# A change to a kernel

A Trainium2 kernel in raw Bass. Each change is traced through the code before it is run; then its result is given, and at the end why.

## The inputs

From the reference program:

~~~python
D_MODEL = 1024
BATCH = 1
SEQ = 512
DEPTH = 1
MIX_WIDTH = D_MODEL
CONV_WIDTH = MIX_WIDTH // 2
CONV_GROUPS = 8
CONV_K = 3
MLSTM_HEADS = 4
MLSTM_V_DIM = (MIX_WIDTH - CONV_WIDTH) // MLSTM_HEADS
MLSTM_QK_DIM = MLSTM_V_DIM // 2
CHUNK = 128
D_FF = 2816
FFN_RESIDUAL_SCALE = 0.5
EPS = 1e-6
NEG_INF = -1e30
IN_SIZES = (CONV_WIDTH, CONV_WIDTH, CONV_WIDTH,
            MLSTM_HEADS * MLSTM_QK_DIM, MLSTM_HEADS * MLSTM_QK_DIM,
            MLSTM_HEADS * MLSTM_V_DIM, MLSTM_HEADS * MLSTM_V_DIM,
            2 * MLSTM_HEADS, 2 * MLSTM_HEADS)
W_IN_COLS = sum(IN_SIZES)
N_HEADS = 16
HEAD_DIM = D_MODEL // N_HEADS
D_ATTN = N_HEADS * HEAD_DIM
BLOCK_Q = 128
SB_SCALE = HEAD_DIM ** -0.5
POOL_WINDOWS = (2, 4, 8, 16)
N_POOL_GROUPS = len(POOL_WINDOWS)
D_POOL = D_MODEL
POOL_GROUP_DIM = D_POOL // N_POOL_GROUPS
SPLITS = (D_ATTN, D_ATTN, D_ATTN, D_ATTN, D_POOL, D_POOL, D_MODEL, D_MODEL)
IN_COLS = sum(SPLITS)
_drawn_inputs = setup_inputs
def setup_inputs(seed=0):
    out = dict(first_inputs(seed))
    for name, value in second_inputs(seed + 1).items():
        if name != "x":
            out[name + "_2"] = value
    return out
def setup_inputs(seed=0):
    import zlib
    import numpy as np
    out = dict(_drawn_inputs(seed))
    spreads = {}
    factors = {'conv_b': 4.475,
     'gate_i_bias': 8.0,
     'mlstm_norm': 3.189,
     'norm_ffn2_post': 3.614,
     'norm_gain_2': 8.0,
     'b_ada_2': 8.0,
     'pool_scale_2': 8.0}
    for name, (base, spread) in spreads.items():
        noise = np.random.default_rng([zlib.crc32(name.encode()), seed]).standard_normal(out[name].shape)
        drawn = base * np.exp(spread * noise) if base else spread * noise
        out[name] = __import__('jax').numpy.asarray(drawn.astype(out[name].dtype))
    for name, factor in factors.items():
        out[name] = (out[name] * factor).astype(out[name].dtype)
    return out
~~~

## The kernel

This version passes the check below. Parts that the changes do not touch are left out, as marked.

~~~python
import concourse.bass as bass
from concourse import mybir
from contextlib import ExitStack
fp32 = mybir.dt.float32
f32r = mybir.dt.float32r
bf16 = mybir.dt.bfloat16
ALU = mybir.AluOpType
ACT = mybir.ActivationFunctionType
AX = mybir.AxisListType
P = 128
T = 512
TB = T // P
D = 1024
KD = D // P
FF = 2816
KF = FF // P
SLOT = 2048
CB = SLOT // KD
# ... lines 19 to 22 left out
DK = 64
DV = 128
CONV = 512
QO, KO, VO, OO, GO = 3 * CONV, 3 * CONV + 256, 3 * CONV + 512, 3 * CONV + 1024, 3 * CONV + 1536
PAIRS = 8
WINDOWS = (2, 4, 8, 16)
ZSCALE = 0.125
NFI = 2 * FF // CB
NFO = KF // 2
# ... lines 32 to 37 left out
S_ATT = S_F2O + NFO
S_POOL = S_ATT + 2 * PAIRS
S_FIN = S_POOL + 9
S_OUT = S_FIN + 16
# ... lines 42 to 62 left out
for _, _, during in MIXER:
    for k in sorted(during):
        for step in during[k]:
            if step[0] in ("S", "cols", "bc", "vt", "hy"):
# ... lines 67 to 84 stand in the diff
        if self.i is not None:
            at = self.i * self.per + at
        instruction.then_inc(self.sem, 1)
        self.engine.wait_ge(self.sem, at)
def program(nc, a, out):
    with ExitStack() as ctx:
        keep = ctx
        def sb(name, shape, dt=fp32, where=None):
            return (where or keep).enter_context(nc.sbuf_tensor(name, shape, dt))
# ... lines 94 to 96 left out
        ah = sb("ah", [P, KD, T], f32r)
        al = sb("al", [P, KD, T], f32r)
# ... lines 99 to 107 left out
        ident = sb("ident", [P, P])
# ... lines 109 to 162 left out
        frow, brow, crow = E[0:64, 0, 2, :], E[0:64, 0, 3, :], E[0:64, 1, 0, :]
        with ExitStack() as phase:
            gah = sb("gah", [P, KD, T], f32r, where=phase)
            gal = sb("gal", [P, KD, T], f32r, where=phase)
# ... lines 167 to 182 stand in the diff
            with ExitStack() as inner:
                zb = sb("zb", [P, KD, T], where=inner)
                uS = sb("uS", [P, 2, T], where=inner)
                p1 = sb("p1", [P, 2, T], where=inner)
            mg = sb("mg", [P, KD, T], where=phase)
            sm = sb("sm", [P, 2, T], where=phase)
            sn = sb("sn", [P, 2, T], where=phase)
        sb2, m1, p2, m2, sz = tt, tt, sq, sq, h7
        ps = ctx.enter_context(nc.psum_tensor("ps", [P, 8, T], fp32))
        raw_full = [sem(f"raw_full{i}") for i in range(2)]
        hi_done, lo_done = sem("hi_done"), sem("lo_done")
        slot_used = sem("slot_used")
# ... lines 195 to 204 left out
        rhi_done, rlo_done = sem("rhi_done"), sem("rlo_done")
# ... lines 206 to 216 left out
        q_mm, sig_done, w_done, t_mm, thi_done, tlo_done = sem("q_mm"), sem("sig_done"), sem("w_done"), sem("t_mm"), sem("thi_done"), sem("tlo_done")
        v_mm, vhi_done, vlo_done, pv_mm, ga_done, gah_done, gal_done = sem("v_mm"), sem("vhi_done"), sem("vlo_done"), sem("pv_mm"), sem("ga_done"), sem("gah_done"), sem("gal_done")
        qe_done, ke_done, ve_done, sz_done, zs_done = sem("qe_done"), sem("ke_done"), sem("ve_done"), sem("sz_done"), sem("zs_done")
        u_in, zsig, zb_done, d_done, dhi_done, dlo_done = sem("u_in"), sem("zsig"), sem("zb_done"), sem("d_done"), sem("dhi_done"), sem("dlo_done")
        pw_mm, yb_t, ybh_done, ybl_done = sem("pw_mm"), sem("yb_t"), sem("ybh_done"), sem("ybl_done")
        sm_done, m_done, mg_done = sem("sm_done"), sem("m_done"), sem("mg_done")
# ... lines 223 to 240 left out
        W1I, W1O = wview("w_ffn1_in"), wview("w_ffn1_out")
        W2I, W2O = wview("w_ffn2_in"), wview("w_ffn2_out")
        WMI, WMO = wview("w_mix_in"), wview("w_mix_out")
        WHI, WHO = wview("w_in_2"), wview("w_out_2")
# ... lines 245 to 250 stand in the diff
            for b in range(TB):
                sp.dma_start(xtok[:, b, :], a["x"][0, b * P:(b + 1) * P, :]).then_inc(x_in, 16)
            def load(n, source):
                w = raw[n % 2][:, :].rearrange("p (k c) -> p k c", k=source.shape[1])
                sp.dma_start(w, source).then_inc(raw_full[n % 2], 16)
            def load_two(n, left, right):
                w = raw[n % 2][:, :].rearrange("p (k c) -> p k c", k=KD)
# ... lines 258 to 266 stand in the diff
                with sp.Fori(0, NFO // 2) as i:
                    chunk = [sp.snap(i * 4), sp.snap(i * 4 + 2)]
                    for j in range(2):
                        sp.wait_ge(lo_done, i * 2 + (base_out + j - 1))
                        load(base_out + j, w_out[:, bass.ds(chunk[j], 2), :])
                sp.wait_ge(lo_done, base_out + NFO - 2)
                load(base_out + NFO - 1, w_out[:, 2 * (NFO - 1):2 * NFO, :])
            ffn(S_F1I, W1I, S_F1O, W1O)
            for j, (p, kind, _) in enumerate(MIXER):
                n = S_MIX + j
                sp.wait_ge(lo_done, n - 1)
# ... lines 278 to 282 left out
            for j in range(4):
                sp.wait_ge(lo_done, S_MO + j - 1)
                load(S_MO + j, WMO[:, 2 * MIX_OUT[j]:2 * MIX_OUT[j] + 2, :])
            ffn(S_F2I, W2I, S_F2O, W2O)
            with sp.Fori(0, PAIRS) as p:
                at = [sp.snap(p * P + m * D) for m in range(4)]
                for j in range(2):
                    sp.wait_ge(lo_done, p * 2 + (S_ATT + j - 1))
                    load_two(S_ATT + j, WHI[:, :, bass.ds(at[2 * j], P)], WHI[:, :, bass.ds(at[2 * j + 1], P)])
            for j, (kind, g) in enumerate(POOL_ORDER):
                sp.wait_ge(lo_done, S_POOL + j - 1)
# ... lines 294 to 298 left out
            sp.wait_ge(lo_done, S_POOL + 7)
            load(S_POOL + 8, PWV)
            with sp.Fori(1, 5) as c:
                at = [sp.snap(c * CB + (c0 - CB)) for c0 in (6 * D, 0, 7 * D, 0)]
                for j, w in enumerate((WHI, WBA, WHI, WBB)):
                    sp.wait_ge(lo_done, c * 4 + (S_FIN + j - 5))
                    load(S_FIN + j, w[:, :, bass.ds(at[j], CB)])
            for j in range(4):
                sp.wait_ge(lo_done, S_OUT + j - 1)
# ... lines 308 to 310 left out
            sp.wait_ge(ota_done, 3)
            sp.wait_ge(otv_done, 5)
            for c in half:
                sp.dma_start(view[:, :, c], outS[:, :, c]).then_inc(out_done, 16)
            sp.wait_ge(out_done, 16 * 2)
# ... lines 316 to 320 left out
        def _(pool):
            chain = Chain(pool, pool_self)
# ... lines 323 to 342 left out
            with pool.Fori(0, 3 * KD) as j:
# ... lines 344 to 348 left out
                chain.link(nc.gpsimd.tensor_tensor(ada_raw[:, 0:4, :], ada_raw[:, 0:4, :], ada_raw[:, 4:8, :], ALU.add))
                chain.link(nc.gpsimd.tensor_tensor(ada_raw[:, 0:2, :], ada_raw[:, 0:2, :], ada_raw[:, 2:4, :], ALU.add))
# ... lines 351 to 353 left out
            chain.leave(3 * KD)
            pool.wait_ge(slot_used, S_MIX)
            nc.gpsimd.memset(gh[:].bitcast(fp32), 0.0)
            nc.gpsimd.memset(ux[:, :, 0:1], 0.0)
            nc.gpsimd.memset(ux[:, :, T + 1:T + 2], 0.0)
            nc.gpsimd.memset(gl[:].bitcast(fp32), 0.0).then_inc(gpad, 1)
# ... lines 360 to 366 stand in the diff
            reader = pf_dve if what in DVE_EVAC else pf_act
            evacuated[p, what] = reader, 1 + sum(r is reader for r, _ in evacuated.values())
        R_F1, R_MO, R_F2, R_OUT = 0, NFO, NFO + 4, 2 * NFO + 4
        def whole(o, last, j):
            return (bank_done, 7 * o + j + 1) if j < 7 else (slot_used, last + 1)
# ... lines 372 to 377 left out
        def _(act):
            chain = Chain(act, act_self)
            at = 0
            for name, rows in vectors:
                act.dma_start(par_rows[at:at + rows, :], flat(a[name]).rearrange("(r p) -> r p", p=P)).then_inc(par_in, 16)
# ... lines 383 to 390 left out
            def hi(n, i=0):
                step = landed[n] - landed[n - 2] if n >= 2 else 16
                act.wait_ge(raw_full[n % 2], i * step + landed[n])
                if n >= 2:
                    act.wait_ge(slot_used, i * 2 + (n - 1))
                nc.scalar.activation(wh[n % 2][:], raw[n % 2][:], ACT.Copy).then_inc(hi_done, 1)
# ... lines 397 to 430 left out
            def ffn(f, stage, base_in, base_out):
                def unit(j, i=0):
# ... lines 433 to 476 left out
            def mixer_step(kind, *step):
# ... lines 478 to 515 left out
                elif kind == "split":
                    unit = MIX_OUT[step[0]]
# ... lines 518 to 520 left out
            for n, (p, what, during) in enumerate(MIXER):
# ... lines 522 to 533 left out
                elif what == "o":
                    nc.scalar.activation(sgo[:, 2 * p:2 * p + 2, :], ps[:, b:b + 2, :], ACT.Sigmoid).then_inc(pf_act, 1)
                elif what == "cg":
                    if p:
                        act.wait_ge(*evacuated[0, "hc"])
                    nc.scalar.activation(cgS[:], ps[:, b:b + 2, :], ACT.Copy).then_inc(pf_act, 1)
            act.wait_ge(y_done, 4)
            nc.scalar.activation(ah[:, 0:2, :], yT[:, 6:8, :], ACT.Copy).then_inc(rhi_done, 1)
            hi(S_MO + 1)
            act.wait_ge(*evacuated[1, "bg"])
            nc.scalar.activation(ah[:, 2:4, :], yT[:, 2:4, :], ACT.Copy).then_inc(rhi_done, 1)
# ... lines 545 to 556 left out
            def att_step(step, r):
                kind, h = step[0], step[1] if len(step) > 1 else 0
                if kind == "Q":
                    i = step[2]
                    idx, n = 4 * h + i, (i + 1) * P
                    act.wait_ge(q_mm, r * 8 + (idx + 1))
                    act.wait_ge(w_done, r * 8 + max(idx - 1, 0))
                    nc.scalar.activation(g1[:, idx % 2, 0:n], ps[:, 4 + idx % 2, 0:n], ACT.Sigmoid, scale=-1.0)
                    nc.scalar.activation(be[:, idx % 2, 0:n], ps[:, 4 + idx % 2, 0:n], ACT.Sigmoid).then_inc(sig_done, 1)
                elif kind == "V":
                    act.wait_ge(v_mm, r + 1)
                    act.wait_ge(pv_mm, r * 2)
                    bank = ps[:, 6, :].rearrange("p (b d) -> p b d", d=P)
                    for e in range(2):
                        last = nc.scalar.activation(vph[:, e, :, DK * e:DK * e + DK], bank[:, :, DK * e:DK * e + DK], ACT.Copy)
                    last.then_inc(vhi_done, 1)
                elif kind == "T":
                    i = step[2]
                    idx = 4 * h + i
                    act.wait_ge(t_mm, r * 8 + (idx + 1))
                    act.wait_ge(pv_mm, r * 2 + h)
                    nc.scalar.activation(wTh[:, 0:i + 1, i * P:(i + 1) * P],
                                         ps[:, 6, 0:(i + 1) * P].rearrange("p (b t) -> p b t", t=P), ACT.Copy).then_inc(thi_done, 1)
            def att_out(r):
# ... lines 581 to 609 stand in the diff
                        act.wait_ge(w_done, 8 * PAIRS)
                    else:
                        act.wait_ge(d_done, g)
                    nc.scalar.activation(uS[:], ps[:, b:b + 2, :], ACT.Copy).then_inc(u_in, 1)
                else:
                    act.wait_ge(zb_done, g)
                    nc.scalar.activation(sb2[:], ps[:, b:b + 2, :], ACT.Sigmoid).then_inc(zsig, 1)
            def pool_hi(g):
                act.wait_ge(d_done, g + 1)
                source = p1 if g in (1, 3) else p2
# ... lines 620 to 625 stand in the diff
                    att_out(PAIRS - 1)
# ... lines 627 to 641 stand in the diff
                    act.wait_ge(slot_used, c * 4 + (n + 1))
# ... lines 643 to 656 stand in the diff
            squares(7, lambda j, k: act.wait_ge(x_ready, 8 * 4 + j + 1))
            root(7)
            act.wait_ge(rstd_done, 8)
            for n in OUT_ACT:
                act.wait_ge(ot_mm, n + 1)
                k = OUT_ORDER[n]
                for b in range(TB):
                    last = nc.scalar.activation(outS[:, b, k * P:(k + 1) * P], ps[:, k, b * P:(b + 1) * P], ACT.Copy, scale=r4[:, b:b + 1])
                last.then_inc(ota_done, 1)
        @block.vector
        def _(dve):
            chain = Chain(dve, dve_self)
            def lo(n, i=0):
                dve.wait_ge(hi_done, i * 2 + (n + 1))
                nc.vector.tensor_tensor(wl[n % 2][:], raw[n % 2][:], wh[n % 2][:].bitcast(fp32), ALU.subtract).then_inc(lo_done, 1)
            def variance(stage, bank, spread=True):
# ... lines 673 to 676 left out
                if spread:
                    nc.vector.tensor_tensor(diag[:], ident[:].unsqueeze(1).to_broadcast([P, TB, P]),
                                            r4[:].unsqueeze(2).to_broadcast([P, TB, P]), ALU.mult).then_inc(diag_done, 1)
                    dve.wait_ge(rb_done, stage + 1)
            def pre_norm(stage, pre, gain, shift=False):
                variance(stage, 4)
                def scaled(j):
# ... lines 684 to 686 left out
                    nc.vector.scalar_tensor_tensor(tt[:, j % 2, :], xT[:, k, :], gain(k), ps[:, 4, :], ALU.mult, ALU.mult).then_inc(t_done, 1)
                scaled(0)
                for j, k in enumerate(ORDER):
# ... lines 690 to 692 left out
                    if shift:
                        nc.vector.scalar_tensor_tensor(al[:, k, :], tt[:, j % 2, :], mod[:, k:k + 1], ah[:, k, :].bitcast(fp32),
                                                       ALU.add, ALU.subtract).then_inc(a_ready, 1)
                    else:
                        nc.vector.tensor_tensor(al[:, k, :], tt[:, j % 2, :], ah[:, k, :].bitcast(fp32), ALU.subtract).then_inc(a_ready, 1)
            def scaled_lo(j, pre, gain):
                k = ORDER[j]
                dve.wait_ge(ah_done, 8 * pre + j + 1)
                nc.vector.scalar_tensor_tensor(al[:, k, :], xT[:, k, :], pcol(gain, k), ah[:, k, :].bitcast(fp32),
                                               ALU.mult, ALU.subtract).then_inc(a_ready, 1)
# ... lines 703 to 724 left out
            def ffn(f, stage, base_in, base_out):
                r2 = rstd[:].unsqueeze(1).to_broadcast([P, 2, T])
                def unit(j, i=0):
# ... lines 728 to 730 left out
                def pair(i, units=()):
# ... lines 732 to 738 left out
                    gate = ps[:, 6:8, :] if isinstance(i, int) and i == 0 else ps[:, 0:2, :]
# ... lines 740 to 780 left out
            def mixer_step(kind, *step):
# ... lines 782 to 815 left out
                elif kind == "mm":
# ... lines 817 to 820 left out
                    each = d4[:].unsqueeze(2).to_broadcast([P, TB, DV])
# ... lines 822 to 851 left out
                elif kind == "split":
                    unit = MIX_OUT[step[0]]
                    dve.wait_ge(rhi_done, R_MO + step[0] + 1)
                    nc.vector.tensor_tensor(yl[:, step[0], :, :], yT[:, 2 * unit:2 * unit + 2, :], yh[:, step[0], :, :].bitcast(fp32),
                                            ALU.subtract).then_inc(rlo_done, 1)
            for n, (p, what, during) in enumerate(MIXER):
# ... lines 858 to 863 left out
                if what == "hc":
                    dve.wait_ge(slot_used, S_MIX + n + 1)
                    dve.wait_ge(*evacuated[p, "cg"])
                    nc.vector.tensor_tensor(ux[:, :, 1:T + 1], cgS[:], ps[:, b:b + 2, :], ALU.mult).then_inc(pf_dve, 1)
# ... lines 868 to 876 left out
                elif what == "bg":
                    dve.wait_ge(slot_used, S_MIX + n + 1)
                    nc.vector.tensor_tensor(yT[:, 2 * p:2 * p + 2, :], ct[:], ps[:, b:b + 2, :], ALU.mult).then_inc(pf_dve, 1)
            for j in range(2):
                unit = MIX_OUT[2 + j]
                dve.wait_ge(rhi_done, R_MO + j + 3)
                nc.vector.tensor_tensor(al[:, 2 * j:2 * j + 2, :], yT[:, 2 * unit:2 * unit + 2, :], ah[:, 2 * j:2 * j + 2, :].bitcast(fp32),
                                        ALU.subtract).then_inc(rlo_done, 1)
# ... lines 885 to 888 left out
            lo(S_F2I + 1)
            ffn(1, 4, S_F2I, S_F2O)
            post_norm(5, 2, S_ATT - 1, "norm_ffn2_post", 0.5, 3)
            pre_norm(6, 3, lambda k: gmod[:, k:k + 1], shift=True)
            lo(S_ATT + 1)
            dve.wait_ge(att_init, 1)
            def att_step(step, r):
                kind, h = step[0], step[1] if len(step) > 1 else 0
                if kind == "Q":
# ... lines 898 to 907 stand in the diff
                    for e in range(2):
                        cols = slice(DK * e, DK * e + DK)
                        last = nc.vector.tensor_tensor(vpl[:, e, :, cols], bank[:, :, cols], vph[:, e, :, cols].bitcast(fp32), ALU.subtract)
                    last.then_inc(vlo_done, 1)
                elif kind == "T":
                    i = step[2]
                    idx = 4 * h + i
                    dve.wait_ge(thi_done, r * 8 + (idx + 1))
                    place = (slice(None), slice(0, i + 1), slice(i * P, (i + 1) * P))
                    nc.vector.tensor_tensor(wTl[place], ps[:, 6, 0:(i + 1) * P].rearrange("p (b t) -> p b t", t=P),
                                            wTh[place].bitcast(fp32), ALU.subtract).then_inc(tlo_done, 1)
            def att_out(r):
                one = slice(r, r + 1) if isinstance(r, int) else bass.ds(r, 1)
                dve.wait_ge(pv_mm, r * 2 + 2)
                dve.wait_ge(gah_done, r)
# ... lines 923 to 947 stand in the diff
                if g:
                    dve.wait_ge(dlo_done, g)
                w = WINDOWS[g]
                source, target, reach = uS, p1, 1
                while reach < w:
                    nc.vector.tensor_copy(target[:, :, 0:reach], source[:, :, 0:reach])
                    chain.link(nc.vector.tensor_tensor(target[:, :, reach:T], source[:, :, reach:T], source[:, :, 0:T - reach], ALU.add))
                    source, target, reach = target, (p2 if target is p1 else p1), 2 * reach
                chain.link(nc.vector.tensor_tensor(target[:, :, 0:w], source[:, :, 0:w],
                                                   invc[:, g, 0:w].unsqueeze(1).to_broadcast([P, 2, w]), ALU.mult))
                nc.vector.tensor_tensor(target[:, :, 0:w], target[:, :, 0:w], uS[:, :, 0:w], ALU.subtract)
                nc.vector.scalar_tensor_tensor(target[:, :, w:T], source[:, :, w:T], 1.0 / w, uS[:, :, w:T],
                                               ALU.mult, ALU.subtract).then_inc(d_done, 1)
                dve.wait_ge(dhi_done, g + 1)
                nc.vector.tensor_tensor(dl[:, 2 * g:2 * g + 2, :], target[:], dh[:, 2 * g:2 * g + 2, :].bitcast(fp32),
# ... lines 963 to 974 stand in the diff
                    att_out(PAIRS - 1)
# ... lines 976 to 985 stand in the diff
                else:
                    dve.wait_ge(slot_used, S_FIN)
                part = p1 if g % 2 == 0 else p2
# ... lines 989 to 991 left out
                for c in range(2):
                    last = nc.vector.scalar_tensor_tensor(part[:, c, :], ps[:, 2 * (g % 2) + c, :], pcol("pool_scale_2", 2 * g + c),
                                                          zb[:, 2 * g + c, :], ALU.mult, ALU.mult)
                last.then_inc(yb_t, 1)
                dve.wait_ge(ybh_done, g + 1)
# ... lines 997 to 1003 stand in the diff
                    nc.vector.tensor_tensor(wl[n % 2][:], raw[n % 2][:], wh[n % 2][:].bitcast(fp32), ALU.subtract).then_inc(lo_done, 1)
                    if j == 1:
                        dve.wait_ge(sm_done, c * 2 + 1)
# ... lines 1007 to 1022 stand in the diff
                k = ORDER[j]
                dve.wait_ge(x_ready, 8 * 4 + j + 1)
                if j >= 3:
                    dve.wait_ge(ot_mm, j - 2)
                target = h7[:] if k == 7 else tt[:, j % 2, :]
                nc.vector.tensor_scalar(target, xT[:, k, :], pcol("final_gain_2", k), None, ALU.mult).then_inc(t_done, 1)
            for j, k in enumerate(ORDER):
                dve.wait_ge(*whole(3, S_END - 1, j))
                nc.vector.scalar_tensor_tensor(xT[:, k, :], ps[:, k, :], mod[:, 16 + k:17 + k], xT[:, k, :], ALU.mult, ALU.add).then_inc(x_ready, 1)
# ... lines 1032 to 1035 left out
            for n in OUT_DVE:
                dve.wait_ge(ot_mm, n + 1)
                k = OUT_ORDER[n]
                nc.vector.tensor_tensor(outS[:, :, k * P:(k + 1) * P], ps[:, k, :].rearrange("p (b d) -> p b d", d=P),
                                        r4[:].unsqueeze(2).to_broadcast([P, TB, P]), ALU.mult).then_inc(otv_done, 1)
        @block.tensor
        def _(pe):
# ... lines 1043 to 1046 left out
            def in_slot(n, i, banks, moving, steps=None, ready=None, each=2):
                pe.wait_ge(lo_done, i * each + (n + 1))
                for j, k in enumerate(ORDER):
                    if steps:
                        steps(j)
                    if ready is not None:
                        pe.wait_ge(a_ready, 8 * ready + j + 1)
                    for c in range(2):
                        at = slice(k * CB + c * P, k * CB + (c + 1) * P)
                        last = three(ps[:, banks + c, :], (wh[n % 2][:, at], wl[n % 2][:, at]),
                                     (moving[0][:, k, :], moving[1][:, k, :]), j == 0, j == KD - 1)
                last.then_inc(slot_used, 1)
            def out_slot(n, i, moving, ready, first=False, blocks=range(KD), before=None):
                pe.wait_ge(lo_done, i * 2 + (n + 1))
                pe.wait_ge(rlo_done, ready)
                for kk in range(2):
                    for c in blocks:
                        if kk == 0 and before:
                            before(c)
                        at = slice(kk * D + c * P, kk * D + (c + 1) * P)
                        end = three(ps[:, c, :], (wh[n % 2][:, at], wl[n % 2][:, at]), (moving[0][:, kk, :], moving[1][:, kk, :]),
                                    first and kk == 0, False)
                end.then_inc(slot_used, 1)
            def last_slot(n, moving, ready, o, stage, before=None, whole_bank=None):
                pe.wait_ge(lo_done, n + 1)
                pe.wait_ge(rlo_done, ready)
                for j, c in enumerate(ORDER):
                    for kk in range(2):
                        at = slice(kk * D + c * P, kk * D + (c + 1) * P)
                        end = three(ps[:, c, :], (wh[n % 2][:, at], wl[n % 2][:, at]), (moving[0][:, kk, :], moving[1][:, kk, :]),
# ... lines 1077 to 1100 left out
            def ffn(f, pre, stage, base_in, base_out, o):
                def pair(i):
                    first = isinstance(i, int) and i == 0
# ... lines 1104 to 1117 left out
                def unit(j, i=0, **more):
                    out_slot(base_out + j, i, (rh[:, j % 2, :, :], rl[:, j % 2, :, :]), i * 2 + ((R_F1, R_F2)[f] + j + 1), **more)
                def free(c):
                    if c == 0:
                        pe.wait_ge(gt_done, (f + 1) * NFO)
                    if c == 2:
                        pe.wait_ge(ut_done, (f + 1) * NFO)
# ... lines 1125 to 1150 left out
            def mixer_step(kind, *step):
# ... lines 1152 to 1161 left out
                elif kind == "cols":
                    pe.wait_ge(erow_done, 1)
                    bank = use_work(kind)
                    for w, source in enumerate((crow, erow)):
                        for b in range(TB):
                            at = (w * TB + b) * 64
# ... lines 1168 to 1179 left out
                elif kind == "vt":
                    p, h = step
                    pe.wait_ge(*evacuated[p, "v"])
                    bank = use_work(kind, *step)
# ... lines 1184 to 1186 left out
                elif kind == "mm":
# ... lines 1188 to 1194 left out
                    for sums_of in ("numerator", "denominator"):
                        for j, (t, b) in enumerate(seen):
                            if sums_of == "numerator":
                                target, moving = ps[:, 6, t * P:(t + 1) * P], vS[:, h, b, :]
                            else:
                                target, moving = ps[:, 7, t:t + 1], ones[:, 0:1]
                            last = nc.tensor.matmul(target, E[:, u % 2, b, t * P:(t + 1) * P], moving, start=j == 0, stop=j == len(seen) - 1)
                    last.then_inc(u_mm, 1)
                elif kind == "hy":
                    p, h = step
                    pe.wait_ge(hn_done, 2 * p + h + 1)
                    bank = use_work(kind, *step)
# ... lines 1207 to 1216 left out
            def free(c):
                if c == 4:
                    pe.wait_ge(wk_free, len(WORK))
                    pe.wait_ge(h_done, 8)
                if c == 0:
                    pe.wait_ge(*evacuated[1, "hc"])
                if c == 2:
                    pe.wait_ge(*evacuated[1, "bg"])
            for j in range(3):
                moving = (yh[:, j, :, :], yl[:, j, :, :]) if j < 2 else (ah[:, 0:2, :], al[:, 0:2, :])
                out_slot(S_MO + j, 0, moving, R_MO + j + 1, first=j == 0, blocks=[4, 5, 6, 7, 0, 1, 2, 3], before=free if j == 0 else None)
            last_slot(S_F2I - 1, (ah[:, 2:4, :], al[:, 2:4, :]), R_MO + 4, 1, 3, lambda: pe.wait_ge(h7_done, 2))
# ... lines 1229 to 1232 left out
            spread(6, 4)
            def att_step(step, r):
                kind, h = step[0], step[1] if len(step) > 1 else 0
                if kind == "Q":
# ... lines 1237 to 1247 stand in the diff
                    pe.wait_ge(tlo_done, r * 8)
                    for b in range(TB):
                        last = nc.tensor.transpose(ps[:, 6, b * P:(b + 1) * P], v2[:, b * P:(b + 1) * P], ident[:])
                    last.then_inc(v_mm, 1)
                elif kind == "T":
                    i = step[2]
                    idx = 4 * h + i
                    pe.wait_ge(w_done, r * 8 + (idx + 1))
                    if idx == 0:
                        pe.wait_ge(vlo_done, r + 1)
# ... lines 1258 to 1264 stand in the diff
                    if h == 0:
                        pe.wait_ge(ga_done, r)
                    for b in range(TB):
                        last = three(ps[:, 7, b * P:T], (vph[:, h, b, :], vpl[:, h, b, :]), (wTh[:, b, b * P:T], wTl[:, b, b * P:T]),
                                     h == 0 and b == 0, h == 1 and b == TB - 1)
                    last.then_inc(pv_mm, 1)
            def steps_of(j, r):
                def steps(k):
                    for step in ATT_STEPS.get(8 * j + k, []):
                        att_step(step, r)
# ... lines 1275 to 1292 stand in the diff
                in_slot(S_POOL + j, 0, 2 * (j % 2), (ah, al), steps=steps_of(j, PAIRS - 1) if j < 2 else None)
            n = S_POOL + 8
            pe.wait_ge(lo_done, n + 1)
            for g in range(4):
# ... lines 1297 to 1299 left out
                else:
                    pe.wait_ge(yb_t, g - 1)
                for c in range(2):
                    for k in range(2):
                        at = slice((2 * g + k) * CB + c * P, (2 * g + k) * CB + (c + 1) * P)
# ... lines 1305 to 1325 stand in the diff
                for b in range(TB):
                    source = h7[:, b * P:(b + 1) * P] if k == 7 else tt[:, j % 2, b * P:(b + 1) * P]
                    last = nc.tensor.transpose(ps[:, k, b * P:(b + 1) * P], source, ident[:])
                last.then_inc(ot_mm, 1)
            last_slot(S_END - 1, (ah[:, 6:8, :], al[:, 6:8, :]), R_OUT + 4, 3, 7, lambda: None, lambda j: turn(j) if j else None)
# ... lines 1331 to 1346 left out
~~~

## The check

Each version is built for the chip and then run in the instruction-level simulator with its race detector on. The run must end, and the outputs must be finite and agree with the reference within bounds. A version can fail by a data race, a semaphore race, a deadlock, NaN or inf, wrong values, a read of memory that it has not written, or a refusal by the build. The simulator fills memory that was never written with NaN and refuses most reads of bytes that still belong to an earlier tile. The race detector takes semaphore waits and drains, with what follows from them, as order. Queue order serves between TensorE's matmuls and transposes, except in the row-tile case below; on another engine it does not order a compute instruction's write after an earlier compute instruction's read, whatever the distance. It also counts as data races, when nothing orders them, two engines on one PSUM bank and 32-partition quadrant, reads included; two matmuls from different row tiles of one tiling mode into one bank and quadrant; and two Pool instructions in which different Q7 cores both read or both write the same 16 partitions, the cores being counted from each operand's start partition. A wait on an engine's compute instruction covers its earlier compute instructions. Most reads of SBUF or PSUM bytes last written under another tensor's name are refused, padding included.

## Change 1, to the kernel above

~~~diff
--- before.py
+++ after.py
@@ -67,18 +67,18 @@
                 WORK[step] = len(WORK) + 1
 MIX_OUT = (0, 2, 3, 1)
 DVE_EVAC = ("hc", "bg")
-ATT_STEPS = {0: [("Q", 0, 0)], 1: [("Q", 0, 1), ("V",)], 2: [("Q", 0, 2)], 3: [("Q", 0, 3), ("T", 0, 0)],
-             4: [("T", 0, 1), ("Q", 1, 0)], 5: [("T", 0, 2), ("Q", 1, 1)], 6: [("T", 0, 3), ("Q", 1, 2)],
-             7: [("Q", 1, 3)], 8: [("PV", 0)], 9: [("T", 1, 0)], 10: [("T", 1, 1)], 11: [("T", 1, 2)],
+ATT_STEPS = {0: [("Q", 0, 0)], 1: [("V",), ("Q", 0, 1)], 2: [("Q", 0, 2)], 3: [("Q", 0, 3)],
+             4: [("T", 0, 0), ("Q", 1, 0)], 5: [("T", 0, 1), ("Q", 1, 1)], 6: [("T", 0, 2), ("Q", 1, 2)],
+             7: [("T", 0, 3), ("Q", 1, 3)], 8: [("PV", 0)], 9: [("T", 1, 0)], 10: [("T", 1, 1)], 11: [("T", 1, 2)],
              12: [("T", 1, 3)], 14: [("PV", 1)]}
 class Chain:
     def __init__(self, engine, sem):
         self.engine, self.sem, self.base, self.n, self.i, self.per = engine, sem, 0, 0, None, 0
-    def enter(self, i, per):
-        self.base, self.n, self.i, self.per = self.base + self.n, 0, i, per
-    def leave(self, times):
+    def enter(self, i, per, start=0):
+        self.base, self.n, self.i, self.per = self.base + self.n - start * per, 0, i, per
+    def leave(self, end):
         assert self.n == self.per, self.n
-        self.base, self.n, self.i = self.base + times * self.per, 0, None
+        self.base, self.n, self.i = self.base + end * self.per, 0, None
     def link(self, instruction):
         self.n += 1
         at = self.base + self.n
@@ -167,16 +167,17 @@
             with ExitStack() as inner:
                 wTh = sb("wTh", [P, TB, T], f32r, where=inner)
                 wTl = sb("wTl", [P, TB, T], f32r, where=inner)
-                Gc = sb("Gc", [P, TB, T + 1], where=inner)
-                Wt = sb("Wt", [P, 4, T], where=inner)
+                Gc = sb("Gc", [P, P * TB * (TB + 1) // 2 + TB], where=inner)
+                Wt = sb("Wt", [P, P * TB * (TB + 1) // 2], where=inner)
                 vph = sb("vph", [P, 2, TB, P], f32r, where=inner)
                 vpl = sb("vpl", [P, 2, TB, P], f32r, where=inner)
                 zs = sb("zs", [P, T], where=inner)
                 ga = sb("ga", [P, T], where=inner)
                 be = sb("be", [P, 2, T], where=inner)
                 g1 = sb("g1", [P, 2, T], where=inner)
-                q2 = sb("q2", [P, T], where=inner)
-                k2 = sb("k2", [P, T], where=inner)
+                q2 = sb("q2", [P, 2, T], f32r, where=inner)
+                k2 = sb("k2", [P, 2, T], f32r, where=inner)
+                kl = sb("kl", [P, T], f32r, where=inner)
                 v2 = sb("v2", [P, T], where=inner)
             dh = sb("dh", [P, KD, T], f32r, where=phase)
             dl = sb("dl", [P, KD, T], f32r, where=phase)
@@ -245,6 +246,11 @@
         WBA, WBB = wview("w_branch_a_2"), wview("w_branch_b_2")
         WAD = wview("w_ada_2")
         PWV = a["pool_w_2"].rearrange("o g (k p) c -> p (o g k) c", p=P)
+        def gc_at(i):
+            return i * (i + 1) // 2 * P + i
+        def wt_of(i):
+            return Wt[:, i * (i + 1) // 2 * P:(i + 1) * (i + 2) // 2 * P]
+        HALF = slice(0, DK), slice(DK, 2 * DK)
         block = ctx.enter_context(nc.Block())
         @block.sync
         def _(sp):
@@ -258,9 +264,15 @@
                 sp.dma_start(w[:, :, 0:P], left).then_inc(raw_full[n % 2], 16)
                 sp.dma_start(w[:, :, P:2 * P], right).then_inc(raw_full[n % 2], 16)
             def ffn(base_in, w_in, base_out, w_out):
-                with sp.Fori(0, NFI // 2) as i:
+                if base_in:
+                    sp.wait_ge(lo_done, base_in - 1)
+                load(base_in, w_in[:, :, 0:CB])
+                if base_in:
+                    sp.wait_ge(lo_done, base_in)
+                load(base_in + 1, w_in[:, :, FF:FF + CB])
+                with sp.Fori(1, NFI // 2) as i:
                     gate, up = sp.snap(i * CB), sp.snap(i * CB + FF)
-                    sp.wait_ge(lo_done, i * 2 + max(base_in - 1, 0))
+                    sp.wait_ge(lo_done, i * 2 + (base_in - 1))
                     load(base_in, w_in[:, :, bass.ds(gate, CB)])
                     sp.wait_ge(lo_done, i * 2 + base_in)
                     load(base_in + 1, w_in[:, :, bass.ds(up, CB)])
@@ -360,7 +372,7 @@
             pool.wait_ge(slot_used, S_ATT)
             nc.gpsimd.memset(vph[:].bitcast(fp32), 0.0)
             for i in range(TB):
-                nc.gpsimd.memset(Gc[:, i, (i + 1) * P:(i + 1) * P + 1], 1.0)
+                nc.gpsimd.memset(Gc[:, gc_at(i + 1) - 1:gc_at(i + 1)], 1.0)
             nc.gpsimd.memset(vpl[:].bitcast(fp32), 0.0).then_inc(att_init, 1)
         evacuated = {}
         for p, what, _ in MIXER:
@@ -581,29 +593,43 @@
                 act.wait_ge(ga_done, r + 1)
                 nc.scalar.activation(gah[:, bass.ds(r, 1), :] if not isinstance(r, int) else gah[:, r:r + 1, :],
                                      ga[:].unsqueeze(1), ACT.Copy).then_inc(gah_done, 1)
-            def att_slot(i, j):
-                hi(S_ATT + j + 2, i)
+            def att_read(i, j):
                 act.wait_ge(slot_used, i * 2 + (S_ATT + j + 1))
                 if j == 0:
-                    nc.scalar.activation(q2[:], ps[:, 0, :], ACT.Copy, scale=ZSCALE).then_inc(qe_done, 1)
+                    act.wait_ge(q_mm, i * 8)
+                    for e in range(2):
+                        last = nc.scalar.activation(k2[HALF[e], e, :], ps[HALF[e], 1, :], ACT.Copy)
+                    last.then_inc(qe_done, 1)
+                    for e in range(2):
+                        last = nc.scalar.activation(q2[HALF[e], e, :], ps[HALF[e], 0, :], ACT.Copy, scale=ZSCALE)
+                    last.then_inc(qe_done, 1)
+                    act.wait_ge(qe_done, i * 3 + 1)
+                    for e in range(2):
+                        last = nc.scalar.activation(k2[HALF[1 - e], e, :], k2[HALF[e], e, :].bitcast(fp32), ACT.Copy)
+                    last.then_inc(qe_done, 1)
                 else:
                     nc.scalar.activation(v2[:], ps[:, 2, :], ACT.Copy).then_inc(ve_done, 1)
                     act.wait_ge(zs_done, i)
                     nc.scalar.activation(sz[:], ps[:, 3, :], ACT.Sigmoid).then_inc(sz_done, 1)
-            att_slot(0, 0)
-            att_slot(0, 1)
-            with act.Fori(0, PAIRS - 1) as r:
+            def att_round(r):
                 for j in range(2):
                     for s in range(8):
+                        if s == 4:
+                            hi(S_ATT + j + 3, r)
                         for step in ATT_STEPS.get(8 * j + s, []):
                             att_step(step, r)
                     if j == 1:
                         att_out(r)
-                    att_slot(r + 1, j)
+                    att_read(r + 1, j)
+            att_read(0, 0)
+            hi(S_ATT + 2)
+            att_read(0, 1)
+            att_round(0)
+            with act.Fori(1, PAIRS - 1) as r:
+                att_round(r)
             def pool_slot(j):
                 kind, g = POOL_ORDER[j]
                 b = 2 * (j % 2)
-                hi(S_POOL + j + 2)
                 act.wait_ge(slot_used, S_POOL + j + 1)
                 if kind == "u":
                     if g == 0:
@@ -620,6 +646,8 @@
                 nc.scalar.activation(dh[:, 2 * g:2 * g + 2, :], source[:], ACT.Copy).then_inc(dhi_done, 1)
             for j in range(2):
                 for s in range(8):
+                    if s == 4:
+                        hi(S_POOL + j + 1)
                     for step in ATT_STEPS.get(8 * j + s, []):
                         att_step(step, PAIRS - 1)
                 if j == 1:
@@ -627,15 +655,21 @@
                     pool_hi(0)
                 pool_slot(j)
             for j in range(2, 8):
+                hi(S_POOL + j + 1)
                 kind, g = POOL_ORDER[j - 1]
                 if kind == "u":
                     pool_hi(g)
                 pool_slot(j)
+            hi(S_FIN)
             for g in range(4):
                 act.wait_ge(yb_t, g + 1)
                 nc.scalar.activation(dh[:, 2 * g:2 * g + 2, :], (p1 if g % 2 == 0 else p2)[:], ACT.Copy).then_inc(ybh_done, 1)
             hi(S_FIN + 1)
-            with act.Fori(0, 4) as c:
+            def out_hi(j):
+                act.wait_ge(mg_done, j + 1)
+                nc.scalar.activation(ah[:, 2 * j:2 * j + 2, :], mg[:, 2 * j:2 * j + 2, :], ACT.Copy).then_inc(rhi_done, 1)
+            def branches(c):
+                first, last = (isinstance(c, int) and c == x for x in (0, 3))
                 for j in range(4):
                     n = S_FIN + j
                     act.wait_ge(raw_full[n % 2], c * 32 + landed[n + 2])
@@ -643,14 +677,20 @@
                     nc.scalar.activation(wh[n % 2][:], raw[n % 2][:], ACT.Copy).then_inc(hi_done, 1)
                     if j == 0:
                         act.wait_ge(m_done, c * 2)
-                        nc.scalar.activation(sm[:], ps[:, 0:2, :], ACT.Sigmoid).then_inc(sm_done, 1)
+                        gate = ps[:, 4:6, :] if first else ps[:, 0:2, :]
+                        nc.scalar.activation(sm[:], gate, ACT.Sigmoid).then_inc(sm_done, 1)
                     elif j == 2:
                         act.wait_ge(ybl_done, 4)
                         act.wait_ge(m_done, c * 2)
                         nc.scalar.activation(sn[:], ps[:, 0:2, :], ACT.Sigmoid).then_inc(sm_done, 1)
-            for j in range(4):
-                act.wait_ge(mg_done, j + 1)
-                nc.scalar.activation(ah[:, 2 * j:2 * j + 2, :], mg[:, 2 * j:2 * j + 2, :], ACT.Copy).then_inc(rhi_done, 1)
+                        if last:
+                            for unit in range(3):
+                                out_hi(unit)
+            branches(0)
+            with act.Fori(1, 3) as c:
+                branches(c)
+            branches(3)
+            out_hi(3)
             for j in range(2):
                 hi(S_OUT + j + 2)
             load_root(3)
@@ -898,10 +938,11 @@
                     i = step[2]
                     idx, n = 4 * h + i, (i + 1) * P
                     dve.wait_ge(sig_done, r * 8 + (idx + 1))
-                    chain.link(nc.vector.tensor_tensor_scan(Gc[:, i, 0:n][:, ::-1], g1[:, idx % 2, 0:n][:, ::-1],
+                    at = gc_at(i)
+                    chain.link(nc.vector.tensor_tensor_scan(Gc[:, at:at + n][:, ::-1], g1[:, idx % 2, 0:n][:, ::-1],
                                                             zero1[:].to_broadcast([P, n]), 1.0, ALU.mult, ALU.add))
                     dve.wait_ge(t_mm, r * 8 + max(idx - 3, 0))
-                    nc.vector.tensor_tensor(Wt[:, idx % 4, 0:n], be[:, idx % 2, 0:n], Gc[:, i, 1:n + 1], ALU.mult).then_inc(w_done, 1)
+                    nc.vector.tensor_tensor(wt_of(i), be[:, idx % 2, 0:n], Gc[:, at + 1:at + n + 1], ALU.mult).then_inc(w_done, 1)
                 elif kind == "V":
                     dve.wait_ge(vhi_done, r + 1)
                     bank = ps[:, 6, :].rearrange("p (b d) -> p b d", d=P)
@@ -923,25 +964,37 @@
                 nc.vector.tensor_tensor(ga[:], ps[:, 7, :], zs[:], ALU.mult).then_inc(ga_done, 1)
                 dve.wait_ge(gah_done, r + 1)
                 nc.vector.tensor_tensor(gal[:, one, :], ga[:].unsqueeze(1), gah[:, one, :].bitcast(fp32), ALU.subtract).then_inc(gal_done, 1)
-            def att_slot(i, j):
-                lo(S_ATT + j + 2, i)
+            def att_read(i, j):
                 if j == 0:
-                    dve.wait_ge(slot_used, i * 2 + (S_ATT + 1))
-                    nc.vector.tensor_copy(k2[:], ps[:, 1, :]).then_inc(ke_done, 1)
+                    dve.wait_ge(qe_done, i * 3 + 1)
+                    dve.wait_ge(q_mm, i * 8)
+                    for e in range(2):
+                        nc.vector.tensor_tensor(kl[HALF[e], :], ps[HALF[e], 1, :], k2[HALF[e], e, :].bitcast(fp32), ALU.subtract)
+                    dve.wait_ge(qe_done, i * 3 + 2)
+                    for e in range(2):
+                        last = nc.vector.scalar_tensor_tensor(q2[HALF[1 - e], e, :], ps[HALF[e], 0, :], ZSCALE, q2[HALF[e], e, :].bitcast(fp32),
+                                                              ALU.mult, ALU.subtract)
+                    last.then_inc(ke_done, 1)
                 else:
                     dve.wait_ge(sz_done, i + 1)
                     nc.vector.tensor_tensor(zs[:], sz[:], ps[:, 3, :], ALU.mult).then_inc(zs_done, 1)
-            att_slot(0, 0)
-            att_slot(0, 1)
-            with dve.Fori(0, PAIRS - 1) as r:
-                chain.enter(r, 8)
+            def att_round(r):
                 for j in range(2):
                     for s in range(8):
+                        if s == 4:
+                            lo(S_ATT + j + 3, r)
                         for step in ATT_STEPS.get(8 * j + s, []):
                             att_step(step, r)
                     if j == 1:
                         att_out(r)
-                    att_slot(r + 1, j)
+                    att_read(r + 1, j)
+            att_read(0, 0)
+            lo(S_ATT + 2)
+            att_read(0, 1)
+            att_round(0)
+            with dve.Fori(1, PAIRS - 1) as r:
+                chain.enter(r, 8, 1)
+                att_round(r)
             chain.leave(PAIRS - 1)
             def pooled(g):
                 dve.wait_ge(u_in, g + 1)
@@ -963,12 +1016,13 @@
                                         ALU.subtract).then_inc(dlo_done, 1)
             def pool_slot(j):
                 kind, g = POOL_ORDER[j]
-                lo(S_POOL + j + 2)
                 if kind == "z":
                     dve.wait_ge(zsig, g + 1)
                     nc.vector.tensor_tensor(zb[:, 2 * g:2 * g + 2, :], sb2[:], ps[:, 2 * (j % 2):2 * (j % 2) + 2, :], ALU.mult).then_inc(zb_done, 1)
             for j in range(2):
                 for s in range(8):
+                    if s == 4:
+                        lo(S_POOL + j + 1)
                     for step in ATT_STEPS.get(8 * j + s, []):
                         att_step(step, PAIRS - 1)
                 if j == 1:
@@ -976,10 +1030,12 @@
                     pooled(0)
                 pool_slot(j)
             for j in range(2, 8):
+                lo(S_POOL + j + 1)
                 kind, g = POOL_ORDER[j - 1]
                 if kind == "u":
                     pooled(g)
                 pool_slot(j)
+            lo(S_FIN)
             for g in range(4):
                 if g < 3:
                     dve.wait_ge(pw_mm, g + 1)
@@ -997,7 +1053,12 @@
                 nc.vector.tensor_tensor(dl[:, 2 * g:2 * g + 2, :], part[:], dh[:, 2 * g:2 * g + 2, :].bitcast(fp32),
                                         ALU.subtract).then_inc(ybl_done, 1)
             lo(S_FIN + 1)
-            with dve.Fori(0, 4) as c:
+            def out_lo(j):
+                dve.wait_ge(rhi_done, R_OUT + j + 1)
+                nc.vector.tensor_tensor(al[:, 2 * j:2 * j + 2, :], mg[:, 2 * j:2 * j + 2, :], ah[:, 2 * j:2 * j + 2, :].bitcast(fp32),
+                                        ALU.subtract).then_inc(rlo_done, 1)
+            def branches(c):
+                last = isinstance(c, int) and c == 3
                 for j in range(4):
                     n = S_FIN + j
                     dve.wait_ge(hi_done, c * 4 + (n + 3))
@@ -1007,16 +1068,20 @@
                         dve.wait_ge(mg_done, c)
                         dve.wait_ge(slot_used, c * 4 + (n + 1))
                         nc.vector.tensor_tensor(m1[:], sm[:], ps[:, 2:4, :], ALU.mult).then_inc(m_done, 1)
+                    elif j == 2 and last:
+                        for unit in range(3):
+                            out_lo(unit)
                     elif j == 3:
                         dve.wait_ge(sm_done, c * 2 + 2)
                         dve.wait_ge(slot_used, c * 4 + (n + 1))
                         nc.vector.tensor_tensor(m2[:], sn[:], ps[:, 2:4, :], ALU.mult).then_inc(m_done, 1)
                         dve.wait_ge(m_done, c * 2 + 2)
                         nc.vector.tensor_tensor(mg[:, bass.ds(c * 2, 2), :], m1[:], m2[:], ALU.add).then_inc(mg_done, 1)
-            for j in range(4):
-                dve.wait_ge(rhi_done, R_OUT + j + 1)
-                nc.vector.tensor_tensor(al[:, 2 * j:2 * j + 2, :], mg[:, 2 * j:2 * j + 2, :], ah[:, 2 * j:2 * j + 2, :].bitcast(fp32),
-                                        ALU.subtract).then_inc(rlo_done, 1)
+            branches(0)
+            with dve.Fori(1, 3) as c:
+                branches(c)
+            branches(3)
+            out_lo(3)
             for j in range(2):
                 lo(S_OUT + j + 2)
             def gained(j):
@@ -1237,11 +1302,12 @@
                     i = step[2]
                     idx, n = 4 * h + i, (i + 1) * P
                     if idx == 0:
-                        pe.wait_ge(qe_done, r + 1)
+                        pe.wait_ge(qe_done, r * 3 + 3)
                         pe.wait_ge(ke_done, r + 1)
                     pe.wait_ge(sig_done, r * 8 + max(idx - 1, 0))
                     bank, d = ps[:, 4 + idx % 2, :], slice(DK * h, DK * h + DK)
-                    nc.tensor.matmul(bank[:, 0:n], q2[d, i * P:n], k2[d, 0:n], start=True, stop=False)
+                    nc.tensor.matmul(bank[:, 0:n], q2[:, h, i * P:n], k2[:, h, 0:n], start=True, stop=False)
+                    nc.tensor.matmul(bank[:, 0:n], q2[d, h, i * P:n], kl[d, 0:n], start=False, stop=False)
                     nc.tensor.matmul(bank[:, i * P:n], identb[:], maskS[:], start=False, stop=True).then_inc(q_mm, 1)
                 elif kind == "V":
                     pe.wait_ge(ve_done, r + 1)
@@ -1258,7 +1324,7 @@
                     else:
                         pe.wait_ge(tlo_done, r * 8 + idx)
                     for b in range(i + 1):
-                        last = nc.tensor.transpose(ps[:, 6, b * P:(b + 1) * P], Wt[:, idx % 4, b * P:(b + 1) * P], ident[:])
+                        last = nc.tensor.transpose(ps[:, 6, b * P:(b + 1) * P], wt_of(i)[:, b * P:(b + 1) * P], ident[:])
                     last.then_inc(t_mm, 1)
                 elif kind == "PV":
                     pe.wait_ge(tlo_done, r * 8 + (4 * h + 4))
@@ -1275,18 +1341,21 @@
                 return steps
             in_slot(S_ATT, 0, 0, (ah, al), ready=3)
             in_slot(S_ATT + 1, 0, 2, (ah, al))
-            with pe.Fori(0, PAIRS - 1) as r:
-                pe.wait_ge(qe_done, r + 1)
+            def att_round(r):
+                pe.wait_ge(qe_done, r * 3 + 3)
                 pe.wait_ge(ke_done, r + 1)
                 in_slot(S_ATT + 2, r, 0, (ah, al), steps=steps_of(0, r))
                 pe.wait_ge(ve_done, r + 1)
                 pe.wait_ge(zs_done, r + 1)
                 in_slot(S_ATT + 3, r, 2, (ah, al), steps=steps_of(1, r))
+            att_round(0)
+            with pe.Fori(1, PAIRS - 1) as r:
+                att_round(r)
             pool_read = {"u": u_in, "z": zb_done}
             for j in range(8):
                 if j < 2:
-                    for s in ((qe_done, ke_done), (ve_done, zs_done))[j]:
-                        pe.wait_ge(s, PAIRS)
+                    pe.wait_ge(*((qe_done, 3 * PAIRS) if j == 0 else (ve_done, PAIRS)))
+                    pe.wait_ge((ke_done, zs_done)[j], PAIRS)
                 else:
                     kind, g = POOL_ORDER[j - 2]
                     pe.wait_ge(pool_read[kind], g + 1)
@@ -1305,21 +1374,31 @@
                         last = three(ps[:, 2 * (g % 2) + c, :], (wh[n % 2][:, at], wl[n % 2][:, at]),
                                      (dh[:, 2 * g + k, :], dl[:, 2 * g + k, :]), k == 0, k == 1)
                 last.then_inc(pw_mm if g < 3 else slot_used, 1)
-            with pe.Fori(0, 4) as c:
+            def branches(c):
+                first = isinstance(c, int) and c == 0
                 for j, moving in enumerate(((ah, al), (gah, gal), (ah, al), (dh, dl))):
                     if j % 2 == 0:
-                        pe.wait_ge(yb_t, 3)
-                        pe.wait_ge(sm_done, c * 2 + j // 2)
+                        if not first or j:
+                            pe.wait_ge(yb_t, 3)
+                            pe.wait_ge(sm_done, c * 2 + j // 2)
                     else:
                         pe.wait_ge(yb_t, 4)
                         pe.wait_ge(m_done, c * 2 + j // 2)
                         pe.wait_ge(gal_done, PAIRS)
                     if j == 3:
                         pe.wait_ge(ybl_done, 4)
-                    in_slot(S_FIN + j, c, 2 * (j % 2), moving, each=4)
-            pe.wait_ge(m_done, 8)
+                    in_slot(S_FIN + j, c, 4 if first and j == 0 else 2 * (j % 2), moving, each=4)
+            branches(0)
+            with pe.Fori(1, 4) as c:
+                branches(c)
+            def free(c):
+                if c == 0:
+                    pe.wait_ge(sm_done, 8)
+                if c == 2:
+                    pe.wait_ge(m_done, 8)
             for j in range(3):
-                out_slot(S_OUT + j, 0, (ah[:, 2 * j:2 * j + 2, :], al[:, 2 * j:2 * j + 2, :]), R_OUT + j + 1, first=j == 0)
+                out_slot(S_OUT + j, 0, (ah[:, 2 * j:2 * j + 2, :], al[:, 2 * j:2 * j + 2, :]), R_OUT + j + 1, first=j == 0,
+                         blocks=[4, 5, 6, 7, 0, 1, 2, 3], before=free if j == 0 else None)
             def turn(j):
                 k = ORDER[j]
                 pe.wait_ge(t_done, 8 * T_OF[7] + j + 1)
~~~

### Trace

1. The hunks in order.
- `ATT_STEPS`: V moves before Q(0,1); the T(0,·) steps move one slot later.
- `Chain.enter` takes `start`; `leave` takes the loop end.
- `Gc` and `Wt` become packed 2-D tensors; `q2`, `k2` become [P,2,T] f32r; `kl` is new.
- `gc_at`, `wt_of`, `HALF` are new.
- SP `ffn`: first trip peeled, waits on `lo_done`.
- Pool: the `Gc` ones move to `gc_at(i+1)-1`.
- ACT: `att_read` replaces `att_slot`, three `qe_done` increments per round, `hi` moves to s == 4; pool-phase `hi` shifts; `branches` peeled, first gate in banks 4:6; `out_hi` moves earlier.
- DVE: packed `Gc`/`Wt`; `att_read` writes `kl` and the low half of `q2` from banks 1 and 0; `lo` shifts; `out_lo` moves earlier.
- PE: Q becomes three matmuls into bank 4 or 5; `qe_done` counts times 3; first branch goes to banks 4:6; output blocks reordered with `free`.

2. Packing. `gc_at` gives 0, 129, 386, 771, 1284; `Gc` has 1280 + 4 = 1284 columns. Block i holds n + 1 columns, and its last column (128, 385, 770, 1283) is the memset 1.0. The read `at+1:at+n+1` ends on that column. `wt_of` gives 0:128, 128:384, 384:768, 768:1280. With idx = 4h + i, `idx % 4` equals i, so the wait `t_mm >= r*8 + idx - 3` guards the same slot as before.

3. Space. `Gc` falls from 8208 to 5136 bytes, `Wt` from 8192 to 5120: 6144 saved. `q2`, `k2` and `kl` add 2048 each: 6144. The net is zero.

4. Chain. `att_round(0)` links 8 times outside the loop. `enter(r, 8, 1)` sets base to B + 8 − 8 = B; trip r = 1 waits for B + 8 + n; `leave(7)` gives B + 56, which is 7 rounds of 8. Pool's `enter` keeps `start=0`.

5. SP peel. For base 0 the first two loads wait on nothing; trip i = 1 waits `lo_done >= 1` before unit 2 overwrites `raw[0]`, and `>= 2` before unit 3. Both name the `lo` of the previous occupant.

6. `hi`/`lo` sequence. After S_ATT+2, round r issues units S_ATT+3+2r and S_ATT+4+2r; r = 6 gives S_ATT+15 and S_POOL. Then S_POOL+1, +2, then +3 to +8, then S_FIN, S_FIN+1: no gap. In `hi(S_ATT+3, r)` the wait is `slot_used >= S_ATT+2+2r`, met when unit S_ATT+1+2r ends, before the round. For j = 1 the wait S_ATT+3+2r was already passed in `att_read(r+1, 0)`. The `landed` table is left out.

7. Deadlock in the new step order? V on PE waits `ve_done` r+1 and `tlo_done` r*8, both from the previous round. T(0,0) waits `vlo_done` and `w_done` 1, issued at s = 1 and s = 0. DVE Q(1,0) waits `t_mm >= r*8+1`, and T(0,0) precedes it at s = 4. Q(1,3) needs `t_mm` r*8+4, from T(0,3) in the same slot, earlier. No cycle appears.

8. `att_read(i, 0)`, PSUM readers. ACT reads bank 1 (qe 3i+1), then bank 0 (qe 3i+2). DVE reads bank 1 after `qe_done >= 3i+1` and bank 0 after `>= 3i+2`, so the two engines never share a bank unordered. PE refills banks 0:2 after `qe_done` r*3+3 and `ke_done` r+1, which covers DVE's earlier `kl` ops.

9. Overwrites of `q2`, `k2`, `kl`. Both engines wait `q_mm >= i*8`, the last Q of round i−1. ACT rewrites `k2` and `q2` high halves that DVE read a round earlier: PE waited `ke_done` before that round's Q, and ACT waits on `q_mm`, so it follows. ACT's own read of `k2[HALF[e], e]` a round earlier is covered through PE's wait on `qe_done` r*3+3. The duplicate copy reads `k2` after `act.wait_ge(qe_done, i*3+1)`. It writes `k2[HALF[1-e], e]`, which DVE does not read. All of `q2`, `k2`, `kl` is written before the first Q.

10. Operands. The DVE ops have one PSUM input and one SBUF input starting at the same partition, `HALF[e]`; only the output moves to the other half, starting at 0 or 64. The Trainium skill ("VectorE: DVE Perf Modes") has the compiler compare SBUF inputs only, and one SBUF input passes that. Whether an ACT output may start on a different partition from its input, the Trainium skill does not say.

11. Values. The first matmul sums q_hi·k_hi and q_lo·k_hi over 128 partitions; the second adds q_hi·k_lo over 64, with `q2[d, h]` and `kl[d]` both starting at 64h. This is the three-term split, scaled by 0.125.

12. Row tiles. Are the three Q matmuls a conflict in one bank? The first and third use 128 rows; the second uses a 64-row tile at row 64h. The rule concerns different row tiles of one tiling mode. In bank 4, 64-row writes come from idx 0, 2 (row 0) and 4, 6 (row 64). Between idx 2 and idx 4 stands `pe.wait_ge(sig_done, r*8+3)`, which follows ACT's wait `q_mm >= r*8+3`, so they are ordered. Across rounds, idx 0 waits `qe_done` r*3+3, which follows `q_mm >= r*8`. The 128-row and 64-row neighbours differ in mode, so queue order serves.

13. First branch into banks 4:6 without `yb_t` or `sm_done` waits. The last ACT read of those banks is Q idx 7 of round 7. PE's T(1,3) waited `w_done` 64, which follows `sig_done` 64. ACT reads `gate` after `slot_used >= S_FIN+1`. At j = 2, banks 0:2 wait `yb_t` 3 and `sm_done` 1. The pool-weight matmuls use banks 0 to 3 only.

14. Early `out_hi(0..2)` at c = 3, j = 2. It overwrites `ah[:, 0:6]`; ACT has waited `slot_used >= 12 + S_FIN + 3`, the end of the last slot that reads (`ah`, `al`). It needs `mg_done` 3, which DVE gives in c = 2. `out_lo` waits `rhi_done`, inheriting that order for `al`. DVE's `out_lo` sits after its `lo` of j = 2 and before j = 3; ACT's `out_hi` needs nothing later from DVE, so no cycle forms.

15. Output blocks. Banks 4, 5 were read with `sm_done` 1, which PE waited on; bank 6 is covered by the `tlo_done` wait of PV(1), bank 7 by `gal_done` 8. Banks 0, 1 wait `sm_done` 8, banks 2, 3 `m_done` 8. `out_slot` j waits `rlo_done` R_OUT+j+1.

16. Pool phase. `hi(S_POOL+j+1)` waits `slot_used >= S_POOL+j`, passed in `pool_slot(j-1)`. `hi(S_FIN)` waits S_FIN−1, the end of unit S_POOL+7, and does not depend on the pool-weight slot. DVE's `lo(S_FIN)` precedes its `yb_t` loop, which ACT waits on only after `hi(S_FIN)`.

17. Weighing. No certain fault was found. The riskiest new access is the 64-row matmul into banks 4 and 5, closed by `pe.wait_ge(sig_done, r * 8 + max(idx - 1, 0))`. Next are the partition-shifting writes to `k2` and `q2`, where a build refusal remains possible. The forecast is a pass.

Verdict before the run: it passes the check (chance of passing: 72 in 100).

### Result

The version passed the check.

## Why change 1 passed

A near version failed with a data race:

~~~text
PsumBankConflict: PSUM bank conflict (core 0): DVE READ(ps) and the earlier Activation READ(ps) both use PSUM bank 1, partitions 0-31, and nothing orders them: the earlier instruction is Activation instruction #367 and engine DVE is only synchronized with Activation instructions through #364.
Prior Instruction I-1176 : ACT Activation out=[dt.float32r@k2_set+65536:[[1024, 64], [1, 512]]] in=[dt.float32@ps_set+512:[[4096, 64], [1, 512]], 0, 1, 0] func=ActivationFunctionType.Copy 
Current Instruction I-2495 : DVE TensorTensor out=[dt.float32r@kl_set:[[512, 64], [1, 512]]] in=[dt.float32@ps_set+512:[[4096, 64], [1, 512]], dt.float32@k2_set:[[1024, 64], [1, 512]]] op=AluOpType.subtract 
~~~

From that version to this one:

~~~diff
--- before.py
+++ after.py
@@ -599,8 +599,12 @@
                     act.wait_ge(q_mm, i * 8)
                     for e in range(2):
-                        nc.scalar.activation(q2[HALF[e], e, :], ps[HALF[e], 0, :], ACT.Copy, scale=ZSCALE)
-                        nc.scalar.activation(k2[HALF[e], e, :], ps[HALF[e], 1, :], ACT.Copy).then_inc(qe_done, 1)
+                        last = nc.scalar.activation(k2[HALF[e], e, :], ps[HALF[e], 1, :], ACT.Copy)
+                    last.then_inc(qe_done, 1)
                     for e in range(2):
-                        last = nc.scalar.activation(k2[HALF[1 - e], e, :], ps[HALF[e], 1, :], ACT.Copy)
+                        last = nc.scalar.activation(q2[HALF[e], e, :], ps[HALF[e], 0, :], ACT.Copy, scale=ZSCALE)
+                    last.then_inc(qe_done, 1)
+                    act.wait_ge(qe_done, i * 3 + 1)
+                    for e in range(2):
+                        last = nc.scalar.activation(k2[HALF[1 - e], e, :], k2[HALF[e], e, :].bitcast(fp32), ACT.Copy)
                     last.then_inc(qe_done, 1)
                 else:
@@ -963,11 +967,12 @@
             def att_read(i, j):
                 if j == 0:
+                    dve.wait_ge(qe_done, i * 3 + 1)
+                    dve.wait_ge(q_mm, i * 8)
                     for e in range(2):
-                        own, other = HALF[e], HALF[1 - e]
-                        dve.wait_ge(qe_done, i * 3 + (e + 1))
-                        if e == 0:
-                            dve.wait_ge(q_mm, i * 8)
-                        nc.vector.scalar_tensor_tensor(q2[other, e, :], ps[own, 0, :], ZSCALE, q2[own, e, :].bitcast(fp32), ALU.mult, ALU.subtract)
-                        last = nc.vector.tensor_tensor(kl[own, :], ps[own, 1, :], k2[own, e, :].bitcast(fp32), ALU.subtract)
+                        nc.vector.tensor_tensor(kl[HALF[e], :], ps[HALF[e], 1, :], k2[HALF[e], e, :].bitcast(fp32), ALU.subtract)
+                    dve.wait_ge(qe_done, i * 3 + 2)
+                    for e in range(2):
+                        last = nc.vector.scalar_tensor_tensor(q2[HALF[1 - e], e, :], ps[HALF[e], 0, :], ZSCALE, q2[HALF[e], e, :].bitcast(fp32),
+                                                              ALU.mult, ALU.subtract)
                     last.then_inc(ke_done, 1)
                 else:
~~~

The tightest place is `att_read(i, 0)`, where ScalarE and VectorE both read PSUM banks 0 and 1. The check counts two engines on one bank and quadrant as a race, reads included. The Trainium skill, "PSUM — Partial Sum Buffer", states the same of the chip: ScalarE and VectorE reading one bank and quadrant together raise a collision error and mostly read wrong data. Message and skill page agree.

In the near version, `dve.wait_ge(qe_done, i * 3 + (e + 1))` with e = 0 covered only ACT's first `q2` and `k2` pair. ACT afterwards read `ps[HALF[e], 1, :]` again for the duplicate `k2[HALF[1 - e], e, :]`. The message names that pair: I-1176 writes `k2_set+65536` (partition 64) from bank 1, partitions 0 to 63; I-2495 reads the same partitions for `kl`; DVE was synchronized through #364, and the copy is #367.

In this version the duplicate reads SBUF, `k2[HALF[e], e, :].bitcast(fp32)`, behind `act.wait_ge(qe_done, i * 3 + 1)`. Both ACT reads of bank 1 end at count 3i+1, both of bank 0 at 3i+2. DVE reads bank 1 after `dve.wait_ge(qe_done, i * 3 + 1)` and bank 0 after `dve.wait_ge(qe_done, i * 3 + 2)`. The pass is a simulator result; a chip run is not run.

The trace in hindsight. Steps 8 and 9 decided it: they closed the bank 0 and 1 readers and noted the SBUF source of the duplicate. Step 17 ranked the 64-row matmul riskiest; the near run failed in `att_read`. Step 7 is false in "both from the previous round": `ve_done` r+1 for r = 0 comes from `att_read(0, 1)` before any round, and `tlo_done` 0 needs no increment. Step 6 rested on the left-out `landed` table. Step 16 is false for j = 0 in "passed in `pool_slot(j-1)`": no `pool_slot` comes before `hi(S_POOL+1)`, and the wait `slot_used >= S_POOL` was passed in `att_read(7, 1)`. The result settles step 10's doubt for the build and simulator only: the partition-shifting writes were accepted.

To carry over. When a change lets ScalarE and VectorE read the same PSUM bank, list every read of each bank and quadrant on both engines, and check that the count the second engine waits for covers the first engine's last read there, duplicate copies included.
